# A change to a kernel

A Trainium2 kernel in raw Bass. Each change is traced through the code before it is run; then its result is given, and at the end why.

## The inputs

From the reference program:

~~~python
D_MODEL = 1024
BATCH = 1
SEQ = 256
DEPTH = 2
N_META = 16
BLOCK = 128
PAD = BLOCK - N_META
ROPE_THETA = 10000.0
NORM_EPS = 1e-6
MASK_VALUE = -1e30
MLA_HEADS = 8
MLA_Q_LORA = 256
MLA_KV_LORA = 128
MLA_NOPE = 64
MLA_ROPE = 32
MLA_V = 64
MLA_QK = MLA_NOPE + MLA_ROPE
SB_HEADS = 8
SB_HEAD_DIM = 64
DIFF_HEADS = 4
DIFF_HEAD_DIM = 64
DIFF_V_DIM = 2 * DIFF_HEAD_DIM
N_BRANCHES = 3
MLA_OUT = MLA_HEADS * MLA_V
SB_OUT = SB_HEADS * SB_HEAD_DIM
DIFF_QK = DIFF_HEADS * 2 * DIFF_HEAD_DIM
DIFF_OUT = DIFF_HEADS * DIFF_V_DIM
BRANCH_WIDTH = MLA_OUT + SB_OUT + DIFF_OUT
D_FF = 4 * D_MODEL
IN_SIZES = (MLA_Q_LORA, MLA_KV_LORA, MLA_ROPE,
            SB_OUT, SB_OUT, SB_OUT,
            DIFF_QK, DIFF_QK, DIFF_OUT,
            N_BRANCHES * D_MODEL)
IN_COLS = sum(IN_SIZES)
MOBA_HEAD_DIM = 128
MOBA_HEADS = D_MODEL // (2 * MOBA_HEAD_DIM)
MOBA_BLOCK = 256
MOBA_TOPK = 3
MOBA_QBLOCK = 32
GLA_DV = 128
GLA_HEADS = D_MODEL // (2 * GLA_DV)
GLA_DK = GLA_DV // 2
def setup_inputs(seed=0):
    out = dict(first_inputs(seed))
    for name, value in second_inputs(seed + 1).items():
        if name != "x":
            out[name + "_2"] = value
    return out
def setup_inputs(seed=0):
    import zlib
    import numpy as np
    out = dict(_drawn_inputs(seed))
    spreads = {}
    factors = {'mla_cq_norm_g': 8.0,
     'mla_ckv_norm_g': 6.136,
     'mla_q_norm_g': 8.0,
     'mla_k_norm_g': 7.693,
     'diff_q_norm_g': 3.447,
     'diff_k_norm_g': 3.57,
     'diff_out_norm_g': 3.11,
     'gate_b': 6.011,
     'rpe_bias_2': 10.772,
     'ev_gk_b_2': 8.0,
     'ev_norm_2': 27.923,
     'od_a_log_2': 3.989,
     'od_norm_2': 34.313}
    for name, (base, spread) in spreads.items():
        noise = np.random.default_rng([zlib.crc32(name.encode()), seed]).standard_normal(out[name].shape)
        drawn = base * np.exp(spread * noise) if base else spread * noise
        out[name] = __import__('jax').numpy.asarray(drawn.astype(out[name].dtype))
    for name, factor in factors.items():
        out[name] = (out[name] * factor).astype(out[name].dtype)
    return out
~~~

## The kernel

This version passes the check below. Parts that the changes do not touch are left out, as marked.

~~~python
import math
from contextlib import contextmanager
import numpy as np
import concourse.bass as bass
from concourse import mybir
F32 = mybir.dt.float32
ALU = mybir.AluOpType
ACT = mybir.ActivationFunctionType
AX = mybir.AxisListType.X
P = 128
D = 1024
DC = D // P
SEQ = 256
META = 16
T = META + SEQ
DEPTH = 2
# ... lines 17 to 19 left out
TILES = [(0, META), (META, P), (META + P, P)]
# ... lines 21 to 26 left out
NE, TOPK, NG = 64, 6, 8
ROUTED_SCALE = 2.5
ALPHA = float((2 * DEPTH) ** 0.25)
CH = 64
WSLOT = 2048
BIG = 1e30
# ... lines 33 to 38 stand in the diff
    large = exact + (np.log(d / exact) / math.log(2048 / exact) * 16).astype(np.int32)
    return np.where(dist < exact, dist, np.minimum(large, 31))
# ... lines 41 to 47 left out
def shape_constants():
# ... lines 49 to 82 left out
    oh = np.zeros((P, 512))
    j = np.arange(SEQ)
# ... lines 85 to 91 stand in the diff
    at, out = 0, {}
    for n, w in parts:
        out[n] = (at, w)
        at += w
    return out, at
# ... lines 97 to 103 stand in the diff
         ("ln_ffn_b_2", 16), ("ev_gk_b_2", 2), ("ev_norm_2", 1), ("od_conv_w_2", 96), ("od_norm_2", 1), ("c_2", 8)]
COL_AT, COL_N = columns_of(COL_W)
# ... lines 106 to 112 left out
    for L in range(DEPTH):
# ... lines 114 to 134 left out
class Done:
    def __init__(self, nc, name, known):
        self.sem, self.n, self.known = nc.alloc_semaphore(name), 0, known.get(name, {})
        self.at, self.turns, self.loop = {}, {}, None
    def up(self, instruction, *what):
        instruction.then_inc(self.sem, 1)
        self.n += 1
        if what:
            self.at[what] = self.n
        return self.n
    def mark(self, *what):
        self.at[what] = self.n
    def of(self, *what):
        return self.known.get(what, 1)
# ... lines 149 to 151 left out
        what, i = self.loop
        return self.n + self.turns_of(*what) * i
    def turns_of(self, *what):
        return self.known.get(("turns",) + what, 1)
class Ring:
# ... lines 157 to 160 left out
    def landed(self, n):
        return self.ready[n % self.depth], 16 * (n // self.depth + 1)
def advance(steps, n):
    for _ in range(n):
        next(steps, None)
def run(steps):
    for _ in steps:
        pass
# ... lines 169 to 171 left out
def build(nc, io, out_ap, known):
    te, ve, ac, po, sp = nc.tensor, nc.vector, nc.scalar, nc.gpsimd, nc.sync
    sb = nc.alloc_sbuf_tensor
    PS = nc.alloc_psum_tensor("PS", [P, 8, 512], F32)
    CST, COLS, ROWS = sb("CST", [P, CONST_N], F32), sb("COLS", [P, COL_N], F32), sb("ROWS", [P, ROW_N], F32)
    RTR, GKW, RPE = sb("RTR", [P, DEPTH, DC, NE], F32), sb("GKW", [16, 256], F32), sb("RPE", [32, 4], F32)
    NTI = sb("NTI", [P, DEPTH], mybir.dt.int32)
    EIDI = sb("EIDI", [P, DEPTH, 4 + NOV], mybir.dt.int32)
    LAM = sb("LAM", [P, 8], F32)
    X, H = sb("X", [P, DC, T], F32), sb("H", [P, DC, T], F32)
    MODS = sb("MODS", [P, 6 + DEPTH * 48], F32)
    MOD = MODS[:, 6:].rearrange("p (l c) -> p l c", l=DEPTH)
# ... lines 184 to 196 stand in the diff
    stored = nc.alloc_semaphore("stored")
    EPOCHS = DEPTH + 1
    PES = [Done(nc, f"pe_done{e}", known) for e in range(EPOCHS)]
    VES = [Done(nc, f"ve_done{e}", known) for e in range(EPOCHS)]
    ACS = [Done(nc, f"ac_done{e}", known) for e in range(EPOCHS)]
    POS = Done(nc, "po_done", known)
# ... lines 203 to 215 left out
    def cst(name, parts=P):
        a, w = CONST_AT[name]
        return CST[0:parts, a:a + w]
# ... lines 219 to 227 left out
    S = SEQ
# ... lines 229 to 248 left out
    def gates(c, n=1):
# ... lines 250 to 269 left out
    E_LG, E_BC, E_KE, E_QE, E_KN = [area(14080 + 512 * j, 2, S) for j in range(5)]
# ... lines 271 to 287 left out
    class At:
        def __init__(self):
            self.at = 0
        def get(self, *dims):
            self.at += int(np.prod(dims))
            return area(self.at - int(np.prod(dims)), *dims)
    ar = At()
# ... lines 295 to 306 stand in the diff
    B_GU, B_X, B_D = 4, 5, (6, 7)
    def weights(L, e):
        return [io["experts"][L, e, which] for which in range(3)]
    def weights_at(L, e):
        return [io["experts"][L, bass.ds(e, 1), which].rearrange("o p w -> (o p) w") for which in range(3)]
    @contextmanager
    def repeat(engine, done, n, *what):
        before = done.n
        with engine.Fori(0, n) as i:
            done.loop = what, i
            yield i
            done.loop = None
        done.turns[what] = done.n - before
        if isinstance(n, int):
            done.n = before + n * done.turns[what]
    def tensor_program():
        PE, VE, AC = PES[0], VES[0], ACS[0]
        owed, turn, held = [[] for _ in range(8)], [0], []
# ... lines 325 to 327 left out
        def mm(out, lhsT, rhs, start=True, stop=True):
            return te.matmul(out, lhsT, rhs, start=start, stop=stop, skip_group_check=True)
        def transposed(out, src):
            n = src.shape[0]
            return te.matmul(out, src, ident[0:n, 0:n], start=True, stop=True, is_transpose=True, skip_group_check=True)
        def bank(what, *readers):
# ... lines 334 to 337 left out
            for done, label in owed[b]:
                te.wait_ge(done.sem, done.of(*label))
# ... lines 340 to 348 left out
        def used(n=None):
            dense_at[uses[0] - 1 if n is None else n] = (PES.index(PE), PE.n)
        def sum_k(out, lhs, rhs, more=True):
# ... lines 352 to 357 left out
        def feature_steps(what, src, kc, width, n_slots, readers):
            for s in range(n_slots):
                n, slot = uses[0], take(kc, 256)
                for j in range(2):
                    label = what + (2 * s + j,)
# ... lines 363 to 368 left out
        def token_steps(what, src, kc, tiles, n_slots, readers, step=256):
            for s in range(n_slots):
                use, slot = uses[0], take(kc, step)
                for t, (t0, n) in enumerate(tiles):
                    label = what + (s, t)
# ... lines 374 to 691 left out
        def odd_mixer():
# ... lines 693 to 708 left out
            def by_head(what, t, lhs, rhs, readers):
                for q in range(2):
                    label = (what, t, q)
# ... lines 712 to 790 left out
        def moe_layer(L):
            ring = experts[L]
            n = [0]
            def expert(k, w):
                n[0] += 1
                te.wait_ge(*ring.landed(n[0] - 1))
# ... lines 797 to 817 left out
            for bk in (4, 5):
                for done, label in owed[bk]:
                    te.wait_ge(done.sem, done.of(*label))
# ... lines 821 to 824 left out
                PE.up(m, "shared gate up", L, bk)
            for b in range(8):
# ... lines 827 to 832 stand in the diff
                for t in range(2):
                    m = sum_k(PS[:, 2 * t + q, :], [M_EX[:, 1, k, t * P:(t + 1) * P] for k in range(2)],
                              [slot[:, k, 512 * q:512 * q + 512] for k in range(2)])
# ... lines 836 to 844 stand in the diff
                    w = [slots(2 * g + e, DC, 256) for e in range(2)]
# ... lines 846 to 850 left out
            def down(slots, what):
                w = [slots(e, 2, D) for e in range(2)]
                for q in range(2):
                    for f in range(2):
                        for e in range(2):
# ... lines 856 to 872 stand in the diff
                    te.wait_ge(*ring.landed(first + j))
                    return ring.slot(first + j, k, w)
                return of
            def landed_in(first, i):
                def of(j, k, w):
                    sem, count = ring.landed(first + j)
# ... lines 879 to 928 stand in the diff
                    for e in range(2):
# ... lines 930 to 935 stand in the diff
                    m = mm(PS[:, 2 * t + q, :], M_PWT[:, t, :], M_YE[:, q, :], start=False, stop=False)
                PE.up(m, "summed", L, q)
            for b in range(8):
                owed[b] = []
            te.wait_ge(VE.sem, VE.of("y", L, 0))
            te.wait_ge(AC.sem, AC.of("y", L, 1))
            te.wait_ge(VE.sem, VE.of("y", L, 2))
            te.wait_ge(AC.sem, AC.of("y", L, 3))
            for c in range(DC):
                o = bank(("yt", L, c), VE)
                for t in range(2):
                    m = transposed(o[:, t * P:(t + 1) * P], M_Y[:, t, c * P:(c + 1) * P])
                PE.up(m, "yt", L, c)
            layer_norm(("ffn ln", L))
        te.wait_ge(first_loads, 64)
        te.wait_ge(VE.sem, VE.of("acc zeroed"))
        for L in range(DEPTH):
            first_layer(L)
        te.wait_ge(VE.sem, VE.of("ff2 ends", DEPTH - 1))
        ada_sum(PS[:, 0, 0:6], ("last ada sums",))
# ... lines 956 to 968 stand in the diff
            ve.wait_ge(VE.sem, VE.so_far())
# ... lines 970 to 987 left out
        def norm_rope(what, TMt, gain, d, nope, cos, sin, work, L):
# ... lines 989 to 999 left out
            x1, x2 = TMt[:, :, :, nope:nope + hf], TMt[:, :, :, nope + hf:d]
# ... lines 1001 to 1032 left out
        def ada_chunks(s, turn):
            sem, count = ada_landed[s], turn
# ... lines 1035 to 1169 left out
                ve.wait_ge(AC.sem, AC.of("gates", L, br))
# ... lines 1171 to 1482 left out
        def moe_layer(L):
# ... lines 1484 to 1527 left out
            own()
            VE.up(ve.tensor_tensor(M_WT, M_WT, sm.broadcast_to([P, 2, NE]), ALU.mult))
# ... lines 1530 to 1536 stand in the diff
            own()
# ... lines 1538 to 1543 stand in the diff
                VE.up(ve.tensor_scalar(M_FROM, M_CNT, float(q * CAP), None, ALU.is_gt))
                own()
                VE.up(ve.tensor_tensor(M_XE, M_XE, M_FROM, ALU.add))
# ... lines 1547 to 1549 left out
            VE.up(ve.tensor_scalar(M_EVEN, cst("entry")[:, 0:NOV:2], M_FROM[:, NE - 1:NE], None, ALU.is_lt))
# ... lines 1551 to 1553 left out
            VE.up(ve.tensor_scalar(M_NT[:, 1:2], M_NT[:, 0:1], 1.0, None, ALU.add))
            own()
# ... lines 1556 to 1565 stand in the diff
            ve.wait_ge(AC.sem, AC.of("shared sigmoid", L))
            VE.up(ve.tensor_tensor(ex, ex, gp, ALU.mult))
# ... lines 1568 to 1610 stand in the diff
                VE.up(ve.tensor_tensor(M_HM, M_HM, PS[:, B_GU, 256:512], ALU.mult), *what, "hidden")
                if before:
# ... lines 1613 to 1633 stand in the diff
            ve.wait_ge(PE.sem, PE.of("summed", L, 1))
            for t in range(2):
                VE.up(ve.tensor_copy(M_Y[:, t, 0:512], PS[:, 2 * t, :]), "y", L, 2 * t)
            for c in range(DC):
                VE.up(ve.tensor_scalar(X2[:, c, :], X2[:, c, :], ALPHA, None, ALU.mult))
            own()
            for c in range(DC):
                ve.wait_ge(PE.sem, PE.of("yt", L, c))
                VE.up(ve.scalar_tensor_tensor(X2[:, c, :], ps("yt", L, c)[:, 0:S], MOD[:, L, 40 + c:41 + c], X2[:, c, :], ALU.mult, ALU.add),
                      "yt", L, c)
            own()
            layer_norm(("ffn ln", L), lambda c: col("ln_ffn_g_2", 8 * L + c), lambda c: col("ln_ffn_b_2", 8 * L + c))
# ... lines 1646 to 1655 left out
        for L in range(DEPTH):
            first_layer(L)
        ve.wait_ge(PE.sem, PE.of("last ada sums"))
        VE.up(ada_out(PS[:, 0, 0:6], slice(96, 102)))
        own()
        for L in range(DEPTH):
# ... lines 1662 to 1666 left out
        own()
# ... lines 1668 to 1680 stand in the diff
        Copy, Exp, Ln, Square, Abs, Sigmoid = ACT.Copy, ACT.Exp, ACT.Ln, ACT.Square, ACT.Abs, ACT.Sigmoid
        def own():
            if AC.n:
                ac.wait_ge(AC.sem, AC.so_far())
        def act(dst, src, f, bias=0.0, scale=1.0):
            return ac.activation(dst, src, f, bias=bias, scale=scale)
# ... lines 1687 to 1689 left out
        def inverse_root(what, sums, width, n):
            ac.wait_ge(PE.sem, PE.of(*sums))
# ... lines 1692 to 1709 left out
        def norm_rope(what, TMt, d, work, L, between=iter(())):
# ... lines 1711 to 1804 left out
                    ac.wait_ge(VE.sem, VE.of("sb", L, h))
# ... lines 1806 to 1810 left out
                    ac.wait_ge(VE.sem, VE.of("sb", L, h, "logits"))
# ... lines 1812 to 1846 left out
            ac.wait_ge(PE.sem, PE.of(what, "sums"))
            AC.up(act(ST[:, 0:S], ps(what, "sums")[:, 0:S], Copy, scale=1.0 / D), what, "mean")
# ... lines 1849 to 1868 left out
        def even_mixer():
# ... lines 1870 to 1892 left out
            def gla():
# ... lines 1894 to 1902 left out
                last = E_BC.rearrange("p a (n c) -> p a n c", c=CH)[:, :, :, CH - 1]
# ... lines 1904 to 1982 left out
        def moe_layer(L):
            ac.wait_ge(PE.sem, PE.of("router", L))
            AC.up(act(M_SC, ps("router", L)[:, 0:2 * NE].rearrange("p (t e) -> p t e", t=2), Sigmoid), "router", L)
            for t in range(2):
# ... lines 1987 to 2012 stand in the diff
            turns = ac.value_load(NTI[0:1, L:L + 1], min_val=1, max_val=1 + NOV // 2)
            with repeat(ac, AC, turns, "more", L) as i:
                pair(("more", L), lambda done, label: done.of(*label) + done.turns_of("more", L) * i)
            ac.wait_ge(PE.sem, PE.of("before more", L) + PE.turns_of("more", L) * turns)
            ac.wait_ge(VE.sem, VE.of("before more", L) + VE.turns_of("more", L) * turns)
        def moe_end(L):
            ac.wait_ge(PE.sem, PE.of("summed", L, 1))
            for t in range(2):
                AC.up(act(M_Y[:, t, 512:1024], PS[:, 2 * t + 1, :], Copy), "y", L, 2 * t + 1)
            ac.preload_act_table_set("natural_log_exp_and_others")
            layer_norm(("ffn ln", L))
        cut = CONST_AT["mb_add"][0]
        ac.dma_start(X[:], io["xT"]).then_inc(first_loads, 16)
        ac.dma_start(COLS[:], io["cols"]).then_inc(first_loads, 16)
# ... lines 2027 to 2037 left out
        for L in range(DEPTH):
# ... lines 2039 to 2042 left out
        PE, VE, AC = PES[1], VES[1], ACS[1]
# ... lines 2044 to 2046 left out
        PE, VE, AC = PES[2], VES[2], ACS[2]
# ... lines 2048 to 2051 left out
    def gpsimd_program():
        PE, VE, AC = PES[0], VES[0], ACS[0]
        for L in range(DEPTH):
            if L:
                po.wait_ge(VE.sem, VE.of("ff2 ends", L - 1))
            POS.up(po.memset(QTM, 0.0))
            POS.up(po.memset(KTM, 0.0), "mla zeroed", L)
            po.wait_ge(PE.sem, PE.of("mla", L, MLA_H - 1, "out"))
            po.wait_ge(VE.sem, VE.of("attended a", L))
            POS.up(po.memset(DQ, 0.0))
            POS.up(po.memset(DK, 0.0), "diff zeroed", L)
        po.wait_ge(VE.sem, VE.of("even rb", 2))
        po.wait_ge(AC.sem, AC.of("even rb", 3))
        po.dma_start(skew, E_RB).then_inc(skew_stored, 16)
        po.wait_ge(skew_stored, 16)
        for h in range(4):
# ... lines 2068 to 2073 stand in the diff
            for n in range(loads[0], loads[0] + count):
                if n >= dense.depth:
                    epoch, use = dense_at.get(n - dense.depth, (0, 1))
                    sp.wait_ge(PES[epoch].sem, use)
                rows, columns = DENSE[n][3], DENSE[n][5]
                size = rows // P * columns
                sp.dma_start(WD[:, n % dense.depth, 0:size], io["dense"][n, :, 0:size]).then_inc(dense.ready[n % dense.depth], 16)
            loads[0] += count
        def ada_load(L, i, first):
            for s in range(ADA):
                sp.dma_start(WM[:, s], io["ada"][L, 3 * (first + i) + s]).then_inc(ada_landed[s], 16)
        def first_layer(L):
            VE = VES[0]
            load(38)
            for i in range(4):
                load(4)
                if i == 0:
                    sp.wait_ge(VE.sem, VE.of("h2", L))
                else:
                    sp.wait_ge(VE.sem, VE.of("ff1 ada", L) + VE.turns_of("ff1", L) * (i - 1))
                ada_load(L, i, 0)
            for i in range(4):
                load(4)
                if i == 0:
                    sp.wait_ge(VE.sem, VE.of("ff1 ends", L))
                else:
                    sp.wait_ge(VE.sem, VE.of("ff2 ada", L) + VE.turns_of("ff2", L) * (i - 1))
# ... lines 2101 to 2105 left out
        def moe_layer(L):
            PE, VE = PES[L], VES[L]
            ring = experts[L]
            def fill(n, src):
                sem, _ = ring.landed(n)
                sp.dma_start(WM[:, n % ring.depth], src).then_inc(sem, 16)
            def used(label, count=0):
                sp.wait_ge(PE.sem, PE.of(*label) + count)
# ... lines 2114 to 2120 left out
            fill(6, e[1][1])
            used(("shared gate up", L, 5))
# ... lines 2123 to 2132 stand in the diff
                after(("gu", 0))
                fill(n, of(0, 0))
                fill(n + 1, of(0, 1))
                after(("gu", 1))
                fill(n + 2, of(1, 0))
                fill(n + 3, of(1, 1))
# ... lines 2139 to 2150 stand in the diff
                return sp.value_load(EIDI[0:1, L, bass.ds(at, 1)], min_val=0, max_val=NE - 1)
# ... lines 2152 to 2162 stand in the diff
        even_mixer()
        sp.wait_ge(VES[0].sem, VES[0].of("modulations"))
        moe_layer(0)
        odd_mixer()
        sp.wait_ge(PES[1].sem, PES[1].of("kv", 1, 1))
        sp.wait_ge(VES[1].sem, VES[1].of("kv", 1, 1, 1))
        moe_layer(1)
        sp.wait_ge(stored, 16)
# ... lines 2171 to 2175 left out
    counts = {done.sem.name: {**done.at, **{("turns",) + what: n for what, n in done.turns.items()}}
# ... lines 2177 to 2181 left out
def kernel(**inputs):
    import concourse.bacc as bacc
    from concourse.bass_utils import run_bass_kernel_spmd
    get = {k: np.asarray(v) for k, v in inputs.items()}
# ... lines 2186 to 2190 left out
    tokens = np.concatenate([get["meta_tokens"], get["x"][0]], 0)
# ... lines 2192 to 2205 left out
    _, known = program({})
    nc, _ = program(known)
# ... lines 2208 to 2210 left out
~~~

## The check

Each version is built for the chip and then run in the instruction-level simulator with its race detector on. The run must end, and the outputs must be finite and agree with the reference within bounds. A version can fail by a data race, a semaphore race, a deadlock, NaN or inf, wrong values, a read of memory that it has not written, or a refusal by the build. The simulator fills memory that was never written with NaN and refuses most reads of bytes that still belong to an earlier tile.

## Change 1, to the kernel above

~~~diff
--- before.py
+++ after.py
@@ -33,6 +33,8 @@
 CAP = 64
 NOV = SEQ * TOPK // (CAP + 1) + 1
 NENT = NE + NOV
+STATIC = 6
+OUTSIDE = 512
 def rpe_bucket(dist):
     exact = 16
     d = np.maximum(dist, 1).astype(np.float32)
@@ -85,7 +87,8 @@
     oh[rpe_bucket(SEQ - 1 - j), j] = 1
     c["bucket_rev"] = oh
     c["before"] = i[:, None] < i[None]
-    c["iota64"] = np.broadcast_to(np.arange(CAP)[None], (P, CAP))
+    c["iota"] = np.broadcast_to(np.arange(SEQ)[None], (P, SEQ))
+    c["token"] = np.arange(P)[:, None] + np.array([[0, P]]) - OUTSIDE
     c["entry"] = np.broadcast_to(np.arange(NOV)[None], (P, NOV))
     return {n: np.asarray(v, np.float32) for n, v in c.items()}
 def columns_of(parts):
@@ -97,7 +100,7 @@
 CONST_W = [("ident", P), ("ones", P), ("causal_add", SW), ("strict_neg", SW), ("strict_add", SW), ("scan_keep", SW),
            ("mla_cos", 48), ("mla_sin", 48), ("df_cos", 96), ("df_sin", 96), ("mb_add", 384), ("cum", P),
            ("chunk_ones", P), ("strictT", P), ("levelT", 6 * P), ("gla_causalT", CH), ("gla_keep", SEQ),
-           ("bucket_rev", 512), ("before", P), ("iota64", CAP), ("entry", NOV)]
+           ("bucket_rev", 512), ("before", P), ("iota", SEQ), ("token", 2), ("entry", NOV)]
 CONST_AT, CONST_N = columns_of(CONST_W)
 COL_W = [("ln1_g", 16), ("mla_cq_norm_g", 4), ("mla_ckv_norm_g", 2), ("diff_out_norm_g", 2), ("gate_b", 48),
          ("ln2_g", 16), ("ada_b_2", 96), ("ln_mix_g_2", 16), ("ln_mix_b_2", 16), ("ln_ffn_g_2", 16),
@@ -184,13 +187,13 @@
     CA = sb("CA", [P, DC], F32)
     ST = sb("ST", [P, 512], F32)
     EPSC = sb("EPSC", [P, 4], F32)
-    ARENA_N = 19800
+    ARENA_N = 19608
     AR = sb("AR", [P, ARENA_N], F32)
     WD, WM = sb("wdense", [P, 4, WSLOT], F32), sb("wmoe", [P, 6, WSLOT], F32)
     first_loads, later_loads = nc.alloc_semaphore("first_loads"), nc.alloc_semaphore("later_loads")
     dense = Ring(WD, 4, [nc.alloc_semaphore(f"dense_landed{s}") for s in range(4)])
     experts = [Ring(WM, 6, [nc.alloc_semaphore(f"expert_landed{s}_{L}") for s in range(6)]) for L in range(DEPTH)]
-    tails = [[nc.alloc_semaphore(f"tail_landed{s}_{L}") for s in range(2)] for L in range(DEPTH)]
+    tails = [[nc.alloc_semaphore(f"tail_landed{s}_{L}") for s in (1, 2)] for L in range(DEPTH)]
     ADA = 3
     ada_landed = [nc.alloc_semaphore(f"ada_landed{s}") for s in range(ADA)]
     skew_stored, skew_loaded = nc.alloc_semaphore("skew_stored"), nc.alloc_semaphore("skew_loaded")
@@ -295,12 +298,17 @@
     M_SC, M_SE, M_WT = ar.get(2, NE), ar.get(2, 72), ar.get(2, NE)
     M_G8, M_GS, M_GM = ar.get(2, 8, 8), ar.get(2, 12), ar.get(2, 8)
     M_M8, M_RP, M_Y = ar.get(2, 8), ar.get(2, 72), ar.get(2, D)
-    M_RK, M_WA = ar.get(2, NENT + 4), ar.get(2, NENT + 4)
+    M_RK, M_WA = ar.get(2, NENT + 4), ar.get(2, NENT // 2 + 2, 3)
     M_SEL, M_CNT, M_XE = ar.get(2, NE), ar.get(NE), ar.get(NE)
     M_FROM, M_ONES = ar.get(NE), ar.get(NE)
     M_NT, M_EVEN = ar.get(2), ar.get(NOV // 2)
-    M_HT, M_EX, M_XG = ar.get(2, D), ar.get(2, 2, S), ar.get(DC, P)
-    M_PM, M_PW, M_PWT = ar.get(2, 2, CAP), ar.get(2, 2, CAP), ar.get(2, P)
+    M_HT, M_EX, M_XG, M_XT = ar.get(2, D), ar.get(2, 2, S), ar.get(DC, P), ar.get(D)
+    M_PM, M_PWT, M_IW = ar.get(2, 2, CAP), ar.get(2, P), ar.get(NENT // 2 + 2, 3)
+    M_IX = sb("IX", [P, 2], mybir.dt.uint32)
+    M_NUM = ar.get(SEQ)
+    tokens = [nc.dram_tensor(f"tokens{L}", (SEQ, D), F32, kind="Internal").ap() for L in range(DEPTH)]
+    tokens_stored = [nc.alloc_semaphore(f"tokens_stored{L}") for L in range(DEPTH)]
+    tokens_landed = [nc.alloc_semaphore(f"tokens_landed{L}") for L in range(DEPTH)]
     M_HB, M_YE, M_HM = ar.get(2, P), ar.get(2, 512), ar.get(256)
     M_MEM, M_ENT = ar.get(NOV, NE), ar.get(NOV)
     M_T1, M_FP, M_RP1, M_EID = ar.get(NOV, NE), ar.get(NE), ar.get(2, NE), ar.get(4 + NOV)
@@ -827,6 +835,12 @@
                 for done, label in owed[b]:
                     te.wait_ge(done.sem, done.of(*label))
                 owed[b] = []
+            def numbers(p, *label):
+                for t in range(2):
+                    m = mm(PS[:, B_D[1], 0:3], M_PM[:, t], M_WA[:, t, bass.ds(p, 1), :], start=t == 0, stop=t == 1)
+                PE.up(m, *label)
+            te.wait_ge(VE.sem, VE.of("chosen 0", L))
+            numbers(0, "numbers 0", L)
             te.wait_ge(VE.sem, VE.of("shared hidden", L))
             slot = expert(2, D)
             for q in range(2):
@@ -836,9 +850,7 @@
             PE.up(m, "shared down", L)
             def gather(half, what):
                 for c in range(4):
-                    o = PS[:, B_X, c * P:(c + 1) * P]
-                    mm(o, M_HT[:, 0, (4 * half + c) * P:(4 * half + c + 1) * P], M_PM[:, 0], start=True, stop=False)
-                    m = mm(o, M_HT[:, 1, (4 * half + c) * P:(4 * half + c + 1) * P], M_PM[:, 1], start=False, stop=True)
+                    m = transposed(PS[:, B_X, c * P:(c + 1) * P], M_XT[:, (4 * half + c) * P:(4 * half + c + 1) * P])
                 PE.up(m, *what)
             def gate_up(slots, what):
                 for g in range(2):
@@ -856,17 +868,13 @@
                             m = mm(PS[e * CAP:(e + 1) * CAP, B_D[q], :], M_HB[:, f, e * CAP:(e + 1) * CAP],
                                    w[e][:, f, 512 * q:512 * q + 512], start=f == 0, stop=f == 1)
                     PE.up(m, *what, q)
-            def add_up(q):
+            def add_up(q, what):
                 for t in range(2):
                     m = mm(PS[:, 2 * t + q, :], M_PWT[:, t, :], M_YE[:, q, :], start=False, stop=False)
-                return m
+                PE.up(m, *what, q)
             def turn_hidden(what):
                 for f in range(2):
                     m = transposed(PS[:, B_D[0], f * P:(f + 1) * P], M_HM[:, f * P:(f + 1) * P])
-                PE.up(m, *what)
-            def turn_weights(what):
-                for t in range(2):
-                    m = transposed(PS[:, B_D[1], t * P:(t + 1) * P], M_PW[:, t].rearrange("p e s -> p (e s)"))
                 PE.up(m, *what)
             def landed(first):
                 def of(j, k, w):
@@ -879,50 +887,57 @@
                     te.wait_ge(sem, count + 16 * i)
                     return ring.slot(first + j, k, w)
                 return of
-            def pair(what, slots, before, at):
-                PE.mark(*what, "gathered before")
+            def pair(what, p, slots, landings, before, at):
+                PE.at[what + ("added before",)] = PE.n - 1
                 te.wait_ge(AC.sem, at(AC, what + ("x1 read before",)))
                 gate_up(lambda j, k, w: slots(j, k, w), what + ("gu",))
                 if before:
                     te.wait_ge(AC.sem, at(AC, what + ("turned before",)))
+                    te.wait_ge(VE.sem, at(VE, what + ("numbers before",)))
                     down(lambda j, k, w: slots(4 + j, k, w), what + ("d",))
-                te.wait_ge(VE.sem, at(VE, what + ("chosen",)))
+                te.wait_ge(tokens_landed[L], landings)
                 gather(0, what + ("x0",))
                 if before:
                     te.wait_ge(VE.sem, at(VE, what + ("ye", 0)))
-                    add_up(0)
+                    add_up(0, what + ("added",))
                 te.wait_ge(AC.sem, at(AC, what + ("x0",)))
                 gather(1, what + ("x1",))
+                te.wait_ge(VE.sem, at(VE, what + ("chosen",)))
                 if before:
                     te.wait_ge(VE.sem, at(VE, what + ("ye", 1)))
-                    add_up(1)
+                numbers(p + 2, *what, "numbers")
+                if before:
+                    add_up(1, what + ("added",))
                 te.wait_ge(VE.sem, at(VE, what + ("hidden",)))
                 turn_hidden(what + ("hb",))
-                te.wait_ge(VE.sem, at(VE, what + ("pw",)))
-                turn_weights(what + ("pwt",))
-            te.wait_ge(VE.sem, VE.of("first chosen", L))
-            te.wait_ge(VE.sem, VE.of("shared hidden", L))
+            te.wait_ge(VE.sem, VE.of("chosen 1", L))
+            numbers(1, "numbers 1", L)
+            te.wait_ge(tokens_landed[L], 16)
             gather(0, ("first x0", L))
             te.wait_ge(AC.sem, AC.of("first x0", L))
             gather(1, ("first x1", L))
             static = lambda done, label: done.of(*label)
-            pair(("pair0", L), landed(3), False, static)
-            pair(("pair1", L), landed(7), True, static)
-            with repeat(te, PE, NE // 2 - 3, "pairs", L) as i:
-                pair(("pairs", L), landed_in(13, i), True,
+            pair(("pair", L, 0), 0, landed(3), 32, False, static)
+            for p in range(1, STATIC):
+                pair(("pair", L, p), p, landed(7 + 6 * (p - 1)), 16 * (p + 2), True, static)
+            n0 = 7 + 6 * (STATIC - 1)
+            with repeat(te, PE, NE // 2 - 1 - STATIC, "pairs", L) as i:
+                pair(("pairs", L), i + STATIC, landed_in(n0, i), 16 * (STATIC + 2) + 16 * i, True,
                      lambda done, label: done.of(*label) + done.turns_of("pairs", L) * i)
             PE.mark("before more", L)
             turns = te.value_load(NTI[0:1, L:L + 1], min_val=1, max_val=1 + NOV // 2)
             with repeat(te, PE, turns, "more", L) as i:
-                pair(("more", L), landed_in(13 + 6 * (NE // 2 - 3), i), True,
+                pair(("more", L), i + (NE // 2 - 1), landed_in(n0 + 6 * (NE // 2 - 1 - STATIC), i), 16 * (NE // 2 + 1) + 16 * i, True,
                      lambda done, label: done.of(*label) + done.turns_of("more", L) * i)
             te.wait_ge(VE.sem, VE.of("before more", L) + VE.turns_of("more", L) * turns)
             te.wait_ge(AC.sem, AC.of("before more", L) + AC.turns_of("more", L) * turns)
-        def moe_end(L):
+            return turns
+        def moe_end(L, turns):
             ring = tails[L]
             def slots(j, k, w):
                 te.wait_ge(ring[j], 16)
-                return WM[:, j, 0:k * w].rearrange("p (k w) -> p k w", k=k)
+                return WM[:, 1 + j, 0:k * w].rearrange("p (k w) -> p k w", k=k)
+            te.wait_ge(VE.sem, VE.of("last weights", L))
             w = [slots(e, 2, D) for e in range(2)]
             for q in range(2):
                 for f in range(2):
@@ -930,6 +945,7 @@
                         m = mm(PS[e * CAP:(e + 1) * CAP, B_D[q], :], M_HB[:, f, e * CAP:(e + 1) * CAP],
                                w[e][:, f, 512 * q:512 * q + 512], start=f == 0, stop=f == 1)
                 PE.up(m, "last down", L, q)
+            te.wait_ge(tokens_landed[L], 16 * (NE // 2 + 1) + 16 * turns)
             for q in range(2):
                 te.wait_ge(VE.sem, VE.of("last ye", L, q))
                 for t in range(2):
@@ -956,13 +972,13 @@
         te.wait_ge(VE.sem, VE.of("modulations"))
         te.wait_ge(later_loads, 64)
         even_mixer()
-        moe_layer(0)
+        turns = moe_layer(0)
         PE, VE, AC = PES[1], VES[1], ACS[1]
-        moe_end(0)
+        moe_end(0, turns)
         odd_mixer()
-        moe_layer(1)
+        turns = moe_layer(1)
         PE, VE, AC = PES[2], VES[2], ACS[2]
-        moe_end(1)
+        moe_end(1, turns)
     def vector_program():
         PE, VE, AC = PES[0], VES[0], ACS[0]
         def own():
@@ -1530,7 +1546,9 @@
             VE.up(ve.memset(M_RK, -1.0))
             VE.up(ve.memset(M_WA, 0.0))
             own()
-            VE.up(ve.tensor_copy(M_WA[:, :, 0:NE], M_WT))
+            for t in range(2):
+                VE.up(ve.tensor_copy(M_WA[:, t, 0:NE // 2, 1:3], M_WT[:, t].rearrange("p (a b) -> p a b", b=2)))
+                VE.up(ve.tensor_copy(M_WA[:, t, :, 0], cst("token")[:, t:t + 1].broadcast_to([P, NENT // 2 + 2])))
             ve.wait_ge(PE.sem, PE.of("ranks", L))
             rk = M_RK[:, :, 0:NE]
             VE.up(ve.scalar_tensor_tensor(rk, ps("ranks", L)[:, 0:2 * NE].rearrange("p (t e) -> p t e", t=2), 1.0, M_SEL, ALU.add, ALU.mult))
@@ -1538,6 +1556,7 @@
             VE.up(ve.tensor_scalar(rk, rk, -1.0, None, ALU.add))
             VE.up(ve.tensor_copy(M_CNT, ps("ranks", L)[:, 2 * NE:3 * NE]), "ranks", L)
             VE.up(ve.memset(M_ONES, 1.0))
+            VE.up(ve.tensor_scalar(M_NUM, cst("iota"), -float(OUTSIDE), None, ALU.add))
             own()
             VE.up(ve.tensor_scalar(M_XE, M_CNT, float(CAP), None, ALU.is_gt))
             for q in (2, 3):
@@ -1556,10 +1575,14 @@
             VE.up(ve.tensor_copy(NTI[:, L:L + 1], M_NT[:, 1:2]), "turns", L)
             for t in range(2):
                 copy(("ht", L, t, 0), M_HT[:, t, 0:512], ps("ht", L, t, 0))
-            def choose(cols, *label):
-                VE.up(ve.tensor_tensor(M_PM, cst("iota64").unsqueeze(1).unsqueeze(1).broadcast_to([P, 2, 2, CAP]),
-                                       M_RK[:, :, cols].unsqueeze(3).broadcast_to([P, 2, 2, CAP]), ALU.is_equal), *label)
-            choose(slice(0, 2), "first chosen", L)
+            def choose(p, *label):
+                VE.up(ve.tensor_tensor(M_PM, cst("iota")[:, 0:CAP].unsqueeze(1).unsqueeze(1).broadcast_to([P, 2, 2, CAP]),
+                                       M_RK[:, :, bass.ds(p * 2, 2)].unsqueeze(3).broadcast_to([P, 2, 2, CAP]), ALU.is_equal), *label)
+            def numbers(p, column, *label):
+                o = PS[:, B_D[1], 0:3]
+                VE.up(ve.tensor_copy(M_IW[:, bass.ds(p, 1), :], o))
+                VE.up(ve.tensor_scalar(M_IX[:, column:column + 1], o[:, 0:1], float(OUTSIDE), float(SEQ - 1), ALU.add, ALU.min), *label)
+            choose(0, "chosen 0", L)
             ex, hb = M_EX[:, 0], M_EX[:, 1]
             gp = PS[:, 4, :].rearrange("p (f s) -> p f s", f=2)
             up = PS[:, 5, :].rearrange("p (f s) -> p f s", f=2)
@@ -1568,43 +1591,59 @@
             own()
             ve.wait_ge(PE.sem, PE.of("shared gate up", L, 5))
             VE.up(ve.tensor_tensor(hb, ex, up, ALU.mult), "shared hidden", L)
+            ve.wait_ge(PE.sem, PE.of("numbers 0", L))
+            numbers(0, 0, "numbers 0", L)
+            choose(1, "chosen 1", L)
+            ve.wait_ge(PE.sem, PE.of("numbers 1", L))
+            numbers(1, 1, "numbers 1", L)
             ent = cst("entry")
             grid = [P, NOV, NE]
             jb = ent.unsqueeze(2).broadcast_to(grid)
-            VE.up(ve.tensor_tensor(M_FP, M_FROM, M_XE, ALU.subtract))
-            VE.up(ve.tensor_scalar(M_RP1, rk, 1.0, None, ALU.add))
-            VE.up(ve.tensor_tensor(M_MEM, jb, M_FROM.unsqueeze(1).broadcast_to(grid), ALU.is_lt))
-            own()
-            VE.up(ve.tensor_tensor(M_T1, jb, M_FP.unsqueeze(1).broadcast_to(grid), ALU.is_lt))
-            own()
-            VE.up(ve.tensor_tensor(M_MEM, M_MEM, M_T1, ALU.subtract))
-            own()
-            def of_entry(out, values):
-                VE.up(ve.tensor_tensor(M_T1, M_MEM, values.unsqueeze(1).broadcast_to(grid), ALU.mult))
-                own()
-                VE.up(ve.tensor_reduce(out, M_T1, AX, ALU.add))
-                own()
-            of_entry(M_ENT, M_FP)
-            VE.up(ve.tensor_tensor(M_ENT, M_ENT, ent, ALU.subtract))
-            own()
-            VE.up(ve.tensor_scalar(M_ENT, M_ENT, -1.0, float(CAP), ALU.add, ALU.mult))
-            for t in range(2):
-                more = M_RK[:, t, NE:NENT]
-                of_entry(more, M_RP1[:, t])
-                VE.up(ve.tensor_tensor(more, more, M_ENT, ALU.add))
-                own()
-                VE.up(ve.tensor_scalar(more, more, -1.0, None, ALU.add))
-                of_entry(M_WA[:, t, NE:NENT], M_WA[:, t, 0:NE])
-            of_entry(M_EID[:, 4:4 + NOV], cst("iota64")[:, 0:NE])
-            for j in range(4):
-                VE.up(ve.memset(M_EID[:, j:j + 1], float(NE - 4 + j)))
-            own()
-            VE.up(ve.tensor_copy(EIDI[:, L, :], M_EID), "entries", L)
-            def pair(what, cols, next_cols, before, at):
-                ve.wait_ge(PE.sem, at(PE, what + ("gathered before",)))
-                VE.up(ve.tensor_tensor(M_PW, M_PM, M_WA[:, :, cols].unsqueeze(3).broadcast_to([P, 2, 2, CAP]), ALU.mult), *what, "pw")
-                own()
-                choose(next_cols, *what, "chosen")
+            def entries():
+                VE.up(ve.tensor_tensor(M_FP, M_FROM, M_XE, ALU.subtract))
+                VE.up(ve.tensor_scalar(M_RP1, rk, 1.0, None, ALU.add))
+                VE.up(ve.tensor_tensor(M_MEM, jb, M_FROM.unsqueeze(1).broadcast_to(grid), ALU.is_lt))
+                own()
+                VE.up(ve.tensor_tensor(M_T1, jb, M_FP.unsqueeze(1).broadcast_to(grid), ALU.is_lt))
+                own()
+                VE.up(ve.tensor_tensor(M_MEM, M_MEM, M_T1, ALU.subtract))
+                own()
+                yield
+                def of_entry(out, values):
+                    VE.up(ve.tensor_tensor(M_T1, M_MEM, values.unsqueeze(1).broadcast_to(grid), ALU.mult))
+                    own()
+                    sums = M_T1 if len(out.shape) == 2 else M_T1.rearrange("p (a b) e -> p a b e", b=2)
+                    VE.up(ve.tensor_reduce(out, sums, AX, ALU.add))
+                    own()
+                of_entry(M_ENT, M_FP)
+                VE.up(ve.tensor_tensor(M_ENT, M_ENT, ent, ALU.subtract))
+                own()
+                VE.up(ve.tensor_scalar(M_ENT, M_ENT, -1.0, float(CAP), ALU.add, ALU.mult))
+                yield
+                for t in range(2):
+                    more = M_RK[:, t, NE:NENT]
+                    of_entry(more, M_RP1[:, t])
+                    VE.up(ve.tensor_tensor(more, more, M_ENT, ALU.add))
+                    own()
+                    VE.up(ve.tensor_scalar(more, more, -1.0, None, ALU.add))
+                    of_entry(M_WA[:, t, NE // 2:NENT // 2, 1:3], M_WT[:, t])
+                    yield
+                of_entry(M_EID[:, 4:4 + NOV], cst("iota")[:, 0:NE])
+                for j in range(4):
+                    VE.up(ve.memset(M_EID[:, j:j + 1], float(NE - 4 + j)))
+                own()
+                VE.up(ve.tensor_copy(EIDI[:, L, :], M_EID), "entries", L)
+            def weights_turned(p):
+                for q in range(2):
+                    half = slice(CAP * q, CAP * q + CAP)
+                    VE.up(ve.tensor_scalar(M_PWT[half].rearrange("p t s -> p (t s)"), M_NUM[half], M_IW[half, bass.ds(p, 1), 0],
+                                           M_IW[half, bass.ds(p, 1), 1 + q], ALU.is_equal, ALU.mult))
+            def pair(what, p, before, at):
+                VE.at[what + ("numbers before",)] = VE.n
+                if before:
+                    ve.wait_ge(PE.sem, at(PE, what + ("added before",)))
+                    weights_turned(p - 1)
+                choose(p + 2, *what, "chosen")
                 ve.wait_ge(AC.sem, at(AC, what + ("sigmoid",)))
                 VE.up(ve.tensor_tensor(M_HM, M_HM, PS[:, B_GU, 0:256], ALU.mult))
                 own()
@@ -1613,21 +1652,29 @@
                     for q in range(2):
                         ve.wait_ge(PE.sem, at(PE, what + ("d", q)))
                         VE.up(ve.tensor_copy(M_YE[:, q, :], PS[:, B_D[q], :]), *what, "ye", q)
+                ve.wait_ge(PE.sem, at(PE, what + ("numbers",)))
+                numbers(p + 2, 0, *what, "numbers")
             static = lambda done, label: done.of(*label)
             own()
-            pair(("pair0", L), slice(0, 2), slice(2, 4), False, static)
-            pair(("pair1", L), slice(2, 4), slice(4, 6), True, static)
-            with repeat(ve, VE, NE // 2 - 3, "pairs", L) as i:
-                pair(("pairs", L), bass.ds(i * 2 + 4, 2), bass.ds(i * 2 + 6, 2), True,
-                     lambda done, label: done.of(*label) + done.turns_of("pairs", L) * i)
+            more_entries = entries()
+            for p in range(STATIC):
+                pair(("pair", L, p), p, p > 0, static)
+                own()
+                advance(more_entries, 1)
+            run(more_entries)
+            own()
+            with repeat(ve, VE, NE // 2 - 1 - STATIC, "pairs", L) as i:
+                pair(("pairs", L), i + STATIC, True, lambda done, label: done.of(*label) + done.turns_of("pairs", L) * i)
             VE.mark("before more", L)
             turns = ve.value_load(NTI[0:1, L:L + 1], min_val=1, max_val=1 + NOV // 2)
             with repeat(ve, VE, turns, "more", L) as i:
-                pair(("more", L), bass.ds(i * 2 + (NE - 2), 2), bass.ds(i * 2 + NE, 2), True,
-                     lambda done, label: done.of(*label) + done.turns_of("more", L) * i)
+                pair(("more", L), i + (NE // 2 - 1), True, lambda done, label: done.of(*label) + done.turns_of("more", L) * i)
             ve.wait_ge(PE.sem, PE.of("before more", L) + PE.turns_of("more", L) * turns)
             ve.wait_ge(AC.sem, AC.of("before more", L) + AC.turns_of("more", L) * turns)
-        def moe_end(L):
+            return lambda: weights_turned(turns + (NE // 2 - 2))
+        def moe_end(L, last_weights):
+            last_weights()
+            VE.mark("last weights", L)
             for q in range(2):
                 ve.wait_ge(PE.sem, PE.of("last down", L, q))
                 VE.up(ve.tensor_copy(M_YE[:, q, :], PS[:, B_D[q], :]), "last ye", L, q)
@@ -1668,13 +1715,13 @@
         VE.up(ve.tensor_copy(X2, x_moved), "modulations")
         own()
         even_mixer()
-        moe_layer(0)
+        last_weights = moe_layer(0)
         PE, VE, AC = PES[1], VES[1], ACS[1]
-        moe_end(0)
+        moe_end(0, last_weights)
         odd_mixer()
-        moe_layer(1)
+        last_weights = moe_layer(1)
         PE, VE, AC = PES[2], VES[2], ACS[2]
-        moe_end(1)
+        moe_end(1, last_weights)
         VE.mark("finished")
     def scalar_program():
         PE, VE, AC = PES[0], VES[0], ACS[0]
@@ -1987,26 +2034,24 @@
                 copy(("ht", L, t, 1), M_HT[:, t, 512:1024], ps("ht", L, t, 1))
             ac.wait_ge(PE.sem, PE.of("shared gate up", L, 4))
             AC.up(act(M_EX[:, 0], PS[:, 4, :].rearrange("p (f s) -> p f s", f=2), Sigmoid), "shared sigmoid", L)
-            def tokens(half, label, count):
+            def x_half(half, label, count):
                 ac.wait_ge(PE.sem, count)
                 AC.up(act(M_XG[:, 4 * half:4 * half + 4, :], PS[:, B_X, :].rearrange("p (c s) -> p c s", c=4), Copy), *label)
-            tokens(0, ("first x0", L), PE.of("first x0", L))
-            tokens(1, ("first x1", L), PE.of("first x1", L))
+            x_half(0, ("first x0", L), PE.of("first x0", L))
+            x_half(1, ("first x1", L), PE.of("first x1", L))
             def pair(what, at):
-                AC.at[what + ("x1 read before",)] = AC.n - (0 if what[0] == "pair0" else 2)
+                AC.at[what + ("x1 read before",)] = AC.n - (0 if what == ("pair", L, 0) else 1)
                 AC.at[what + ("turned before",)] = AC.n
                 ac.wait_ge(PE.sem, at(PE, what + ("gu", 1)))
                 AC.up(act(M_HM, PS[:, B_GU, 0:256], Sigmoid), *what, "sigmoid")
-                tokens(0, what + ("x0",), at(PE, what + ("x0",)))
-                tokens(1, what + ("x1",), at(PE, what + ("x1",)))
+                x_half(0, what + ("x0",), at(PE, what + ("x0",)))
+                x_half(1, what + ("x1",), at(PE, what + ("x1",)))
                 ac.wait_ge(PE.sem, at(PE, what + ("hb",)))
                 AC.up(act(M_HB, PS[:, B_D[0], 0:2 * P].rearrange("p (f s) -> p f s", f=2), Copy), *what, "hb")
-                ac.wait_ge(PE.sem, at(PE, what + ("pwt",)))
-                AC.up(act(M_PWT, PS[:, B_D[1], 0:2 * P].rearrange("p (t s) -> p t s", t=2), Copy), *what, "pwt")
             static = lambda done, label: done.of(*label)
-            pair(("pair0", L), static)
-            pair(("pair1", L), static)
-            with repeat(ac, AC, NE // 2 - 3, "pairs", L) as i:
+            for p in range(STATIC):
+                pair(("pair", L, p), static)
+            with repeat(ac, AC, NE // 2 - 1 - STATIC, "pairs", L) as i:
                 pair(("pairs", L), lambda done, label: done.of(*label) + done.turns_of("pairs", L) * i)
             AC.mark("before more", L)
             ac.wait_ge(VE.sem, VE.of("turns", L))
@@ -2068,6 +2113,37 @@
             for o, n, c0 in ((255, P, 0), (127, 2 * P, P)):
                 src = bass.AP(tensor=skew.tensor, offset=512 * h + o, ap=[[4 * 512 - 1, P], [1, n]])
                 po.dma_start(E_BIAS[:, h, c0:c0 + n], src).then_inc(skew_loaded, 16)
+        def moe_layer(L):
+            PE, VE, AC = PES[L], VES[L], ACS[L]
+            for t in range(2):
+                po.wait_ge(VE.sem, VE.of("ht", L, t, 0))
+                po.wait_ge(AC.sem, AC.of("ht", L, t, 1))
+                po.dma_start(tokens[L][t * P:(t + 1) * P], M_HT[:, t, :]).then_inc(tokens_stored[L], 16)
+            POS.up(po.memset(M_XT, 0.0), "tokens zeroed", L)
+            po.wait_ge(POS.sem, POS.of("tokens zeroed", L))
+            po.wait_ge(tokens_stored[L], 32)
+            def fetch(column):
+                po.indirect_dma_start(M_XT, None, tokens[L],
+                                      bass.IndirectOffsetOnAxis(M_IX[:, column:column + 1], 0)).then_inc(tokens_landed[L], 16)
+            po.wait_ge(VE.sem, VE.of("numbers 0", L))
+            fetch(0)
+            po.wait_ge(VE.sem, VE.of("numbers 1", L))
+            po.wait_ge(PE.sem, PE.of("first x1", L))
+            fetch(1)
+            for p in range(STATIC):
+                po.wait_ge(VE.sem, VE.of("pair", L, p, "numbers"))
+                fetch(0)
+            with po.Fori(0, NE // 2 - 1 - STATIC) as i:
+                po.wait_ge(VE.sem, VE.of("pairs", L, "numbers") + VE.turns_of("pairs", L) * i)
+                fetch(0)
+            po.wait_ge(VE.sem, VE.of("turns", L))
+            turns = po.value_load(NTI[0:1, L:L + 1], min_val=1, max_val=1 + NOV // 2)
+            with po.Fori(0, turns) as i:
+                po.wait_ge(VE.sem, VE.of("more", L, "numbers") + VE.turns_of("more", L) * i)
+                fetch(0)
+            po.wait_ge(tokens_landed[L], 16 * (NE // 2 + 1) + 16 * turns)
+        for L in range(DEPTH):
+            moe_layer(L)
     def sync_program():
         loads = [0]
         def load(count):
@@ -2123,10 +2199,10 @@
             fill(7, e[2][0])
             used(("shared down", L))
             fill(8, e[3][0])
-            used(("pair0", L, "gu", 0))
+            used(("pair", L, 0, "gu", 0))
             fill(9, e[2][1])
             fill(10, e[3][1])
-            used(("pair0", L, "gu", 1))
+            used(("pair", L, 0, "gu", 1))
             fill(11, e[0][2])
             fill(12, e[1][2])
             def turn(n, of, after):
@@ -2139,12 +2215,17 @@
                 after(("d", 1))
                 fill(n + 4, of(2, 0))
                 fill(n + 5, of(2, 1))
+            for p in range(2, STATIC):
+                gates = [weights(L, 2 * p + q) for q in range(2)]
+                downs = [weights(L, 2 * p - 2 + q) for q in range(2)]
+                turn(1 + 6 * p, lambda which, q: (downs if which == 2 else gates)[q][which], lambda label: used(("pair", L, p - 1) + label))
             per = PE.turns_of("pairs", L)
-            with sp.Fori(0, NE // 2 - 3) as i:
-                gates = [weights_at(L, i * 2 + (4 + q)) for q in range(2)]
-                downs = [weights_at(L, i * 2 + (2 + q)) for q in range(2)]
-                turn(13, lambda which, q: (downs if which == 2 else gates)[q][which],
-                     lambda label: sp.wait_ge(PE.sem, PE.of("pair1", L, *label) + per * i))
+            n0 = 1 + 6 * STATIC
+            with sp.Fori(0, NE // 2 - 1 - STATIC) as i:
+                gates = [weights_at(L, i * 2 + (2 * STATIC + q)) for q in range(2)]
+                downs = [weights_at(L, i * 2 + (2 * STATIC - 2 + q)) for q in range(2)]
+                turn(n0, lambda which, q: (downs if which == 2 else gates)[q][which],
+                     lambda label: sp.wait_ge(PE.sem, PE.of("pair", L, STATIC - 1, *label) + per * i))
             sp.wait_ge(VE.sem, VE.of("entries", L))
             turns = sp.value_load(NTI[0:1, L:L + 1], min_val=1, max_val=1 + NOV // 2)
             def entry(at):
@@ -2152,11 +2233,11 @@
             with sp.Fori(0, turns) as i:
                 gates = [weights_at(L, entry(i * 2 + (2 + q))) for q in range(2)]
                 downs = [weights_at(L, entry(i * 2 + q)) for q in range(2)]
-                turn(13, lambda which, q: (downs if which == 2 else gates)[q][which],
+                turn(n0, lambda which, q: (downs if which == 2 else gates)[q][which],
                      lambda label: sp.wait_ge(PE.sem, PE.of("more", L, *label) - per + per * i))
-            sp.wait_ge(PE.sem, PE.of("before more", L) + per * turns)
+            sp.wait_ge(PE.sem, PE.of("more", L, "gu", 0) - per + per * turns)
             for q in range(2):
-                sp.dma_start(WM[:, q],
+                sp.dma_start(WM[:, 1 + q],
                              weights_at(L, entry(turns * 2 + q))[2]).then_inc(tails[L][q], 16)
         for L in range(DEPTH):
             first_layer(L)
~~~

### Trace

1. The diff in order.
 - Constants: "iota64" becomes "iota" (256 wide), and "token" (2 wide) is added. `ARENA_N` goes from 19800 to 19608. The tails use slots 1 and 2.
 - Arena: `M_WA` is reshaped to (2,46,3); `M_XT`, `M_IW`, `M_NUM` are new and `M_PW` goes. `IX` is a separate uint32 tensor. Two DRAM `tokens` tensors and four semaphores are added.
 - Tensor: `numbers` writes bank 7, `gather` transposes `M_XT`, `turn_weights` goes, six pairs are static, and `moe_end` gains waits.
 - Vector: `choose`, `numbers`, `entries` as a generator, and `weights_turned` writing `M_PWT`.
 - Scalar: the "pwt" copy goes and offsets change.
 - Gpsimd: stores tokens, zeroes `M_XT`, and fetches rows indirectly.
 - Sync: static turns, a new base n0, and an earlier tail wait.

2. Space. Constants grow by 192+2 words, the arena shrinks by 192, and `IX` adds 8 bytes, so the net is about 16 bytes plus padding. The full total cannot be formed. The M_ areas sum as follows: 3236 words through `M_WA`, 3634 through `M_EVEN`, 8754 through `M_XT`, 9404 through `M_IW`, 9660 through `M_NUM`, 11196 through `M_HM`, and 14512 through `M_EID`. That is below 19608. `E_KN` ends at 14080+5*512=16640. Other arena areas are left out.

3. Index bounds. NOV = 1536//65+1 = 24, NENT = 88, and 46 entries stand in `M_WA` and `M_IW`. Turns are at most 13, so the last p is 31+12=43 and p+2=45, which fits. `M_RK` columns 90 and 91 fit in 92. The tail reads `EIDI` at 2*13+1=27 of 28. All fit.

4. Does an empty slot fetch out of bounds or add a false row? Its number is a zero sum. `float(OUTSIDE), float(SEQ - 1), ALU.add, ALU.min` gives 255, a stored row. `M_NUM` spans -512 to -257, so `is_equal` against 0 never holds and its weight is zero. A real slot holds token-512, hence the right row, and half q multiplies by column 1+q, its own expert's weight. Values agree.

5. Fetch counts. Fetches are 0, 1, six static, 25 looped, then `turns`: 33+turns in all. Pair p gathers p+1 and waits 16*(p+2): 32 at p=0, 112 at p=5. The loop starts at p=6 with 16*8, and "more" at p=31 with 16*33. The final wait is 16*(33+turns). Each matches. Can two fetches share the semaphore in flight? Fetch 1 waits "first x1", which follows `te.wait_ge(tokens_landed[L], 16)`. Later fetches wait Vector "numbers", itself after PE numbers, after the gather that waited for the previous landing. One is in flight at a time, as the Trainium skill's DMA page advises for a shared semaphore.

6. Is `M_XT` overwritten while PE reads it, or `M_IX` while a DMA reads it? PE issues both gathers before `numbers(p + 2, *what, "numbers")`, and its matmuls complete in program order by the PSUM page. Vector waits for that count, then writes `M_IX`, then gpsimd fetches. Both hazards close. The memset is followed by its own POS wait, and row stores are waited to 32 before a fetch. The memset itself comes after both "ht" copies on each engine; the mixer's consumers precede these.

7. Bank 7. Numbers 0 comes after every `owed` wait. Numbers 1 waits "chosen 1", which Vector issues after reading numbers 0. Pair 0's numbers 2 waits its "chosen", after Vector read numbers 1. In pair 1, `down` writes bank 7 and first waits "numbers before" = VE.n at pair start, past that read. Later numbers wait "ye" 1. In `moe_end`, "last weights" is later in Vector order than the last numbers read. No collision remains. Bank 6: `down` waits AC "turned before", and `turn_hidden` comes after "ye" 0.

8. `M_PM`: Vector's `choose(p + 2)` follows its earlier wait on the previous "numbers". `M_PWT`: "added before" is PE.n-1; a pair ends with numbers, added 1, hb, so n-1 is added 1. For pair 1 the previous pair ends numbers, hb, which suffices since no add has run. PE's add 0 waits "ye" 0, issued after `weights_turned`. `moe_end` writes `M_PWT` after Vector's "before more" wait on PE. `M_YE` is covered by the same "added before" wait.

9. Scalar offsets: per pair sigmoid, x0, x1, hb; AC.n-1 is x1, and for pair 0 AC.n is first x1. The gate wait before rewriting bank 5 is right. Sigmoid rewrites `M_HM` after the previous "hb" wait.

10. Same-engine reads on Vector. `weights_turned(p-1)` reads an `M_IW` entry written in pair p-3 or earlier; the `own()` inside each pair lies between, and pair 0's outer `own()` covers numbers 0 and 1. At the last call, index turns+30 was written in pair turns+28; later pairs' `own()` closes it. `entries` yields four times, so five advances of six finish it. Its `M_RK` columns 64 to 87 and `M_WA` entries 32 to 43 are disjoint from static reads, which reach entry 7. `M_ENT` before a yield is followed by the next pair's `own()`.

11. Sync. Pair p starts at load 1+6p: p=2 gives 13, after 12; the loop base is 37 on both engines (7+30). Slots are (1+j) mod 6, so gates of group 0 sit in 1 and 2. The tail waits "more" gu 0 with -per+per*turns, which is the last turn's gu 0, after slots 1 and 2 were consumed. `per` equals the "more" turn count because the body is the same. The tail goes to `WM[:, 1 + q]` and PE reads `WM[:, 1 + j]`. The earlier wait is safe.

12. Deadlock. PE numbers 0 needs only "chosen 0", issued before Vector waits for the sigmoid. PE numbers 1 comes after shared down, which needs shared hidden, before Vector's numbers 0 wait. Gpsimd needs Vector numbers and PE first x1. "entries" ends inside the static pairs, before sync needs it. No cycle appears.

13. Legality. Gpsimd touches only SBUF and DRAM. Numbers' `rhs` is [P,1,3] against an output [P,3]; the old code's gather passed `M_PM[:, 0]` as [P,2,64] into 128 columns, so such a flattening is accepted for rhs. `M_PM` as `lhsT` in three dimensions is contiguous. Scalar pointers start at partitions 0 and 64, with operands on the same halves. `weights_turned` looks up `VE` when called, so in `moe_end` it counts in the new epoch, as does "last weights".

14. No fault was followed to a failure. The riskiest new access is the indirect fetch into single-buffered `M_XT`, closed by PE "numbers" following both gathers and Vector waiting on it. Remaining doubt lies in left-out arena areas near 19608 and builder operand checks. The forecast is a pass.

Verdict before the run: it passes the check (chance of passing: 77 in 100).

### Result

The version passed the check.

## Why change 1 passed

A near version failed with a data race:

~~~text
PsumBankConflict: PSUM bank conflict (core 0): PE WRITE(PS) and the earlier DVE READ(PS) both use PSUM bank 7, partitions 0-31, and nothing orders them: the earlier instruction is DVE instruction #1446 and engine PE is only synchronized with DVE instructions through #1444.
Prior Instruction I-9024 : DVE TensorScalarPtr out=[dt.uint32@IX_set:[[2, 128], [1, 1]]] in=[dt.float32@PS_set+3584:[[4096, 128], [1, 1]], 512, 255] op0=AluOpType.add reverse0=False op1=AluOpType.min reverse1=False apply_transpose=False is_tensor_scalar_addr=False is_scalar_tensor_tensor=False is_tensor_tensor_scan=False negate_second_output=False  update:S[ve_done0]++1
[cut]
~~~

From that version to this one:

~~~diff
--- before.py
+++ after.py
@@ -894,4 +894,5 @@
                 if before:
                     te.wait_ge(AC.sem, at(AC, what + ("turned before",)))
+                    te.wait_ge(VE.sem, at(VE, what + ("numbers before",)))
                     down(lambda j, k, w: slots(4 + j, k, w), what + ("d",))
                 te.wait_ge(tokens_landed[L], landings)
@@ -931,5 +932,6 @@
             te.wait_ge(VE.sem, VE.of("before more", L) + VE.turns_of("more", L) * turns)
             te.wait_ge(AC.sem, AC.of("before more", L) + AC.turns_of("more", L) * turns)
-        def moe_end(L):
+            return turns
+        def moe_end(L, turns):
             ring = tails[L]
             def slots(j, k, w):
@@ -944,4 +946,5 @@
                                w[e][:, f, 512 * q:512 * q + 512], start=f == 0, stop=f == 1)
                 PE.up(m, "last down", L, q)
+            te.wait_ge(tokens_landed[L], 16 * (NE // 2 + 1) + 16 * turns)
             for q in range(2):
                 te.wait_ge(VE.sem, VE.of("last ye", L, q))
@@ -970,11 +973,11 @@
         te.wait_ge(later_loads, 64)
         even_mixer()
-        moe_layer(0)
+        turns = moe_layer(0)
         PE, VE, AC = PES[1], VES[1], ACS[1]
-        moe_end(0)
+        moe_end(0, turns)
         odd_mixer()
-        moe_layer(1)
+        turns = moe_layer(1)
         PE, VE, AC = PES[2], VES[2], ACS[2]
-        moe_end(1)
+        moe_end(1, turns)
     def vector_program():
         PE, VE, AC = PES[0], VES[0], ACS[0]
@@ -1637,4 +1640,5 @@
                                            M_IW[half, bass.ds(p, 1), 1 + q], ALU.is_equal, ALU.mult))
             def pair(what, p, before, at):
+                VE.at[what + ("numbers before",)] = VE.n
                 if before:
                     ve.wait_ge(PE.sem, at(PE, what + ("added before",)))
~~~

The tightest place is PSUM bank 7. `numbers` now writes `PS[:, B_D[1], 0:3]`, and Vector's `numbers` reads it twice, into `M_IW` and then into `M_IX`. These are Vector's last instructions in each pair. In the next pair, `down` with q=1 writes the same bank.

Only `te.wait_ge(VE.sem, at(VE, what + ("numbers before",)))` orders that write after those reads. Its count is `VE.n` at the start of the Vector pair, so it includes the `M_IX` read that ended the previous pair.

The near version lacks that wait and its count. Its message names the earlier read #1446, into `IX_set` from `PS_set+3584`, which is 7*512 and so bank 7. PE was synchronized only through #1444, while the `M_IW` copy and the `M_IX` read come next. The "turned before" wait counts ScalarE's `M_HB` copy, which comes after Vector's `hidden` but says nothing about its later `numbers` reads. The PE instruction is cut from the message; by the printed code it is `down` with q=1 in a later pair, since the layer's other bank 7 writes wait for Vector's last read of that bank.

The deciding rule comes from the message: two engines' accesses to one bank and 32 partitions need an order. The Trainium skill's PSUM page gives the same rule by bank × quadrant. A chip was not run.

The trace in hindsight. The forecast was right. Step 7 decided it: it took up `down` on bank 7 and closed it with "numbers before" = VE.n, "past that read", which is the line the near version lacks.



Step 14 named the fetch into `M_XT` as the riskiest access rather than bank 7, so the final ranking missed the place that actually broke nearby. Step 6's claim that the mixer's consumers precede the memset rests on left-out lines, and step 13's acceptance of the [P,1,3] operand is by analogy. The pass settles, for the build and simulator, the operand checks and arena doubts left in step 14; it settles nothing about a chip.

To carry over. When a change gives a PSUM bank a second use, list the last reader of each use and check that the next writer's waits cover that read; here the wait on ScalarE does not cover Vector's later `numbers` reads.
